# A change to a kernel

A Trainium2 kernel in raw Bass. Each change is traced through the code before it is run; then its result is given, and at the end why.

## The inputs

From the reference program:

~~~python
D_MODEL = 1024
BATCH = 1
SEQ = 256
DEPTH = 1
CHUNK = 64
PLE_DIM = 256
EPS = 1e-6
D_SGU = 1024
SGU_BLOCK = 128
SGU_HEADS = 8
SGU_HEAD_DIM = D_SGU // SGU_HEADS
D_CONV = 1024
CONV_WIDTH = 31
D_POOL = 1024
POOL_WINDOWS = (2, 4, 8, 16)
POOL_GROUPS = len(POOL_WINDOWS)
POOL_GROUP_DIM = D_POOL // POOL_GROUPS
N_BRANCH = 3
D_IN = 2 * D_SGU + 2 * D_CONV + D_POOL + N_BRANCH * D_MODEL
SPLITS = (2 * D_SGU, 2 * D_SGU + 2 * D_CONV, 2 * D_SGU + 2 * D_CONV + D_POOL)
D_FF = -(-8 * D_MODEL // (3 * 256)) * 256
HEAD_DIM = 64
N_HEADS_DIL = 8
N_HEADS_SB = 8
D_DIL = N_HEADS_DIL * HEAD_DIM
D_SB = N_HEADS_SB * HEAD_DIM
D_MIX = D_DIL + D_SB
DILATION_PATTERNS = ((128, 1), (512, 4), (2048, 16))
SB_BLOCK = 128
N_GROUPS = 4
EXPERTS_PER_GROUP = 8
N_EXPERTS = N_GROUPS * EXPERTS_PER_GROUP
TOP_K = 2
D_FF_EXPERT = D_MODEL // 2
MOE_BLOCK = 128
NORM_EPS = 1e-6
_drawn_inputs = setup_inputs
def setup_inputs(seed=0):
    out = dict(first_inputs(seed))
    for name, value in second_inputs(seed + 1).items():
        if name != "x":
            out[name + "_2"] = value
    return out
def setup_inputs(seed=0):
    import zlib
    import numpy as np
    out = dict(_drawn_inputs(seed))
    spreads = {}
    factors = {'g_sgu_v': 3.193,
     'b_sgu_v': 8.0,
     'b_dw': 3.369,
     'b_conv_ln': 6.66,
     'b_ada_2': 3.798,
     'g_mix_2': 8.0,
     'g_dil_out_2': 8.0,
     'g_sb_out_2': 8.0,
     'g_ffn_2': 8.0,
     'g_final_2': 2.873}
    for name, (base, spread) in spreads.items():
        noise = np.random.default_rng([zlib.crc32(name.encode()), seed]).standard_normal(out[name].shape)
        drawn = base * np.exp(spread * noise) if base else spread * noise
        out[name] = __import__('jax').numpy.asarray(drawn.astype(out[name].dtype))
    for name, factor in factors.items():
        out[name] = (out[name] * factor).astype(out[name].dtype)
    return out
~~~

## The kernel

This version passes the check below. Parts that the changes do not touch are left out, as marked.

~~~python
from contextlib import ExitStack
import numpy as np
import concourse.bass as bass
from concourse import mybir
F32 = mybir.dt.float32
F32R = mybir.dt.float32r
I32 = mybir.dt.int32
ALU = mybir.AluOpType
ACTF = mybir.ActivationFunctionType
AX = mybir.AxisListType.X
T = 256
D = 1024
NFF = 22
NE = 32
EPS = 1e-6
# ... lines 16 to 20 left out
def constants():
# ... lines 22 to 30 left out
    put("eps", np.full((128, 1), EPS))
# ... lines 32 to 37 left out
    put("mean", np.full((128, 128), 1.0 / D))
# ... lines 39 to 51 left out
    def wait_ge(self, sem, value):
        if value > self.seen.get(id(sem), 0):
            self.eng.wait_ge(sem, value)
            self.seen[id(sem)] = value
    def up(self, sem):
        n = self.count[id(sem)] = self.count.get(id(sem), 0) + 1
        self.latest = sem, n
        return sem
# ... lines 60 to 75 left out
def stream_plan():
    units, first = [], {}
    def plan(stage, name, half, r=slice(None), c=slice(None)):
        first.setdefault(stage, len(units))
        units.append(Unit(lambda I: I[name][0].reshape(-1, I[name].shape[-1])[r, c], half))
    def whole(stage, name, a):
        plan(stage, name, by_columns, c=slice(a, a + 256))
    def rows_of(stage, name, a, n):
        for j in range(n):
            for i in range(2):
                plan(stage, name, by_rows, slice(512 * i, 512 * i + 512), slice(a + 512 * j, a + 512 * j + 512))
# ... lines 87 to 102 left out
    def ada_unit():
        j, half = ADA_ORDER[len(ada) // 2], len(ada) % 2
        ada.append(len(units))
        plan("ada", "w_ada_2", None, slice(512 * half, 512 * half + 512), slice(512 * j, 512 * j + 512))
# ... lines 107 to 120 left out
    for c in range(11):
# ... lines 122 to 124 left out
        plan("wide", "w_ffn_out", by_rows, r=slice(256 * c, 256 * c + 256))
# ... lines 126 to 147 left out
           ("w_dw", 248), ("b_ada_2", 40))
N_COL = sum(n for _, n in COLUMNS)
EXPERT_WEIGHTS = []
for _x in range(NE + 1):
    if _x < NE:
# ... lines 153 to 158 stand in the diff
            return ctx.enter_context(nc.semaphore(name))
        ps = [ctx.enter_context(nc.psum_tensor(f"ps{i}", [128, 512], F32)) for i in range(8)]
        base = (nc.sbuf_base + 31) // 32 * 32
        def at(name, off, n, dt=F32, parts=128):
            assert base + 4 * (off + n) <= nc.sbuf_usable_end, (name, off, n)
            return nc.alloc_sbuf_tensor_at(name, [parts, n], dt, offset=base + 4 * off)[:, :]
        O_X, O_RAW, O_SPL, O_XA, O_XB, O_AR = 3456, 5504, 13696, 25984, 30080, 34176
        TOP = 53208
# ... lines 167 to 173 left out
        before, upto = c_("before"), c_("upto")
# ... lines 175 to 205 left out
        ADA = ar(0, 6144)
# ... lines 207 to 220 left out
        GATE = ADA[:, 5120:6144]
# ... lines 222 to 240 left out
        RING = ([at(f"ring{n}", TOP - 4096 - 4096 * n, 4096) for n in range(2)] +
                [at("ring2", O_RAW, 4096), at("ring3", O_XB, 4096), at("ring4", O_RAW + 4096, 4096)])
        for n in (1, 2, 3):
            RING.append(at(f"ring{n + 4}", O_SPL + 4096 * (w_out_units[n].n % NSP), 4096))
        RING.append(at("ring8", O_XA, 4096))
        SLOT = [r[:, 2048 * i:2048 * i + 2048] for r in RING for i in range(2)]
# ... lines 247 to 259 left out
        SE = [ar(512 + 256 * n, 256) for n in range(2)]
        SWT = [ar(6144 + 256 * n, 256) for n in range(2)]
        HS = [ar(6656 + 256 * n, 256) for n in range(2)]
        HE = [ar(10240 + 128 * n, 128) for n in range(2)]
        YP = [ar(8192 + 1024 * n, 1024) for n in range(2)]
# ... lines 265 to 271 stand in the diff
            NR += n
        def col(name, k):
            a = row_at[name][0] + k
            return COL[:, a:a + 1]
        def tap(k, c):
# ... lines 277 to 299 left out
        so4, so, soe = small(4), small(2), small(2)
# ... lines 301 to 303 left out
        d_ws, d_gmp, d_ada, d_gfp, d_p, d_wr, d_gfi, d_out = (sem(n) for n in (
            "d_ws", "d_gmp", "d_ada", "d_gfp", "d_p", "d_wr", "d_gfi", "d_out"))
# ... lines 306 to 313 left out
        (n_mm, tile0_mm, wsum_mm, mix_mm, mean_mm, pool_mm, wide_mm, xt_mm, mc_mm, mr_mm, sb_mm,
         sbs_mm, sv_mm, di_mm, dt_mm, dv_mm, os_mm, xo_mm, cb_mm, ss_mm, rt_mm, hn_mm, rk_mm, ov_mm, xg_mm, gu_mm,
         turn_mm, down_mm, y0_mm, y_mm) = (
            sem(n) for n in (
            "n_mm tile0_mm wsum_mm mix_mm mean_mm pool_mm wide_mm xt_mm mc_mm mr_mm sb_mm sbs_mm sv_mm "
            "di_mm dt_mm dv_mm os_mm xo_mm cb_mm ss_mm rt_mm hn_mm rk_mm ov_mm xg_mm gu_mm turn_mm down_mm y0_mm y_mm "
            ).split())
        (warm_ok, nsq_ok, dg_ok, v_ok, sig_ok, vs_ok, u_ok, z_ok, g_ok, sq_ok, crs_ok, silu_ok, vnorm_ok, ple_ok, post_ok,
         cond_ok, ffa_ok, pg_ok, hfa_ok, qkv_ok, mr_ok, sbe_ok, die_ok, osq_ok, hs_ok,
         rs_ok, hn_ok, ex_ok, xga_ok, hsa_ok, fin_ok) = (
            sem(n) for n in (
            "warm_ok nsq_ok dg_ok v_ok sig_ok vs_ok u_ok z_ok g_ok sq_ok crs_ok silu_ok vnorm_ok ple_ok post_ok cond_ok "
            "ffa_ok pg_ok hfa_ok qkv_ok mr_ok sbe_ok die_ok osq_ok hs_ok rs_ok hn_ok ex_ok xga_ok "
            "hsa_ok fin_ok "
            ).split())
        (blank_ok, rv_ok, vst_ok, vn_ok, glu_ok, tap_ok, cs_ok, wst_ok, tab_ok, mix_ok, pools_ok, cc_ok, cn_ok,
         bra_ok, brc_ok, brb_ok, az_ok, ada_ok, ffm_ok, mc_ok, pg2_ok, hf_ok, sbm_ok, sbw_ok, dim_ok, lt_ok,
         od_ok, ors_ok, xo_ok, cw_ok, sqa_ok, rsv_ok, route_ok, rk_ok, wl_ok, se_ok, sw_ok, xgv_ok, hsm_ok, he_ok,
         swt_ok, ypv_ok, so_ok) = (
# ... lines 333 to 335 left out
            "cw_ok sqa_ok rsv_ok route_ok rk_ok wl_ok se_ok sw_ok xgv_ok hsm_ok he_ok swt_ok ypv_ok so_ok "
            ).split())
        zero_ok = sem("zero_ok")
        bank_of, taken = {}, {}
# ... lines 340 to 354 left out
        for s, entry in enumerate(EXPERT_WEIGHTS):
            per_slot[place(s)] += 16
            slot_landed[entry] = per_slot[place(s)]
        def slot_of(entry):
            return place(EXPERT_WEIGHTS.index(entry))
        def tensor(e):
# ... lines 361 to 363 left out
            def bank(name):
                i = turn_at[0]
                while i in held:
                    i = (i + 1) % 8
                turn_at[0] = (i + 1) % 8
                bank_of[name] = i
                return i
            def claim(b):
                for s, n in free[b]:
                    w.wait_ge(s, n)
            def norm_tile(bb, n, tt, dg):
                w.wait_ge(dg_ok, 2 * n + tt + 1)
                for k in range(8):
                    o = (k % 2) * 256 + tt * 128
                    claim(bb[k // 2])
# ... lines 379 to 388 left out
            def fm_unit(v, name, xT, ready):
                u = units[v]
                H, L = k8(SPH[u.n % NSP]), k8(SPLO[u.n % NSP])
                b = bank(name)
                claim(b)
                for h in range(2):
                    c = slice(h * 128, h * 128 + 128)
# ... lines 396 to 403 left out
            def tm_part(stage, n, outs, xT, ready, tiles, done):
                u, i = units[first[stage] + n], n % 2
                H, L = k4(SPH[u.n % NSP]), k4(SPLO[u.n % NSP])
                for h in range(2):
                    w.wait_ge(lo_ok, 2 * u.n + h + 1)
                    for tt in tiles:
                        c = slice(tt * 128, tt * 128 + 128)
# ... lines 411 to 419 left out
            def tm_block(stage, j, xT, ready, part=(0, 1)):
                if 0 in part:
                    bb = [bank((stage, j, tt)) for tt in range(2)]
                    for b in bb:
                        claim(b)
# ... lines 425 to 428 left out
            def token_major(stage, xT, ready):
                bb = [bank((stage, j)) for j in range(4)]
                for b in bb:
                    claim(b)
# ... lines 433 to 438 left out
            def wide(v, bb, xT, start, stop, tiles=(0, 1)):
                u = units[v]
                H, L = k2(SPH[u.n % NSP]), k2(SPLO[u.n % NSP])
                for k in range(2):
                    w.wait_ge(lo_ok, 2 * u.n + k + 1)
                    for j in range(2 * tiles[0], 2 * tiles[-1] + 2):
                        cc, cn = slice((j // 2) * 128, (j // 2) * 128 + 128), slice((j % 2) * 512, (j % 2) * 512 + 512)
                        claim(bb[j])
# ... lines 447 to 452 left out
            def channel_mean(name, src):
                b = bank(name)
                claim(b)
                e.matmul(ps[b][:, 0:256], mean, src, start=True, stop=True).then_inc(w.up(mean_mm), 1)
                return b
            cb = bank("conv")
            held.add(cb)
            bb = [bank(("norm1", n)) for n in range(4)]
# ... lines 461 to 473 left out
            def wst_sums():
                w.wait_ge(wst_ok, 1)
                for i in range(2):
                    b = bank(("wsum", i))
                    claim(b)
# ... lines 479 to 481 left out
            def mix(i):
                b = bank(("mix", i))
                claim(b)
# ... lines 485 to 684 left out
            def sb_sums(g):
                w.wait_ge(sbm_ok, 5 * g + 5)
                for h in range(4):
                    b = bank(("sbs", g, h))
                    claim(b)
# ... lines 690 to 704 left out
            def values(name, P, V_, g):
                b = bank((name, g))
                claim(b)
# ... lines 708 to 713 left out
            def di_scores(g):
                w.wait_ge(qkv_ok, qkv_at[f"qd{g}"])
                w.wait_ge(qkv_ok, qkv_at[f"kd{g}"])
                for h in range(4 * g, 4 * g + 4):
                    b = bank(("di", h))
                    claim(b)
# ... lines 720 to 723 left out
            def di_turn(g):
                for h in range(4):
                    w.wait_ge(die_ok, 8 * g + 2 * h + 2)
                    b = bank(("dt", g, h))
                    claim(b)
# ... lines 729 to 732 left out
            def di_values(g):
                w.wait_ge(lt_ok, 4 * g + 4)
                b = bank(("den", g))
                claim(b)
# ... lines 737 to 740 left out
            def o_sum(kind, n):
                b = bank(("os", kind))
                claim(b)
# ... lines 744 to 748 left out
            def spread_gate(j):
                b = bank(("mr", j))
                claim(b)
                e.matmul(ps[b][:, :], ones, GATE[:, 512 * j:512 * j + 512], start=True, stop=True)\
                    .then_inc(w.up(mr_mm), 1)
                free[b] = [(mr_ok, j + 1)]
            def out_part(n, ks, start, stop):
                u = units[first["w_out_2"] + n]
                H, L = k8(SPH[u.n % NSP]), k8(SPLO[u.n % NSP])
                for h in range(2):
                    if start:
                        b = bank(("w_out_2", 2 * n + h))
                        claim(b)
                        held.add(b)
                    b = bank_of["w_out_2", 2 * n + h]
                    c = slice(h * 128, h * 128 + 128)
# ... lines 765 to 797 left out
            b = bank("cb")
            claim(b)
# ... lines 800 to 814 left out
            rb = [bank(("rt", tt)) for tt in range(2)]
            for b in rb:
                claim(b)
# ... lines 818 to 836 left out
            b = bank("ss")
            claim(b)
            w.wait_ge(sqa_ok, 6)
            for tt in range(2):
                c = slice(tt * 128, tt * 128 + 128)
# ... lines 842 to 847 left out
            for i in range(4):
                tt, half = i % 2, i // 2
                hb = bank(("hn", i))
                claim(hb)
# ... lines 852 to 860 left out
            yb = [bank(("y", j)) for j in range(4)]
            held.clear()
            held.update(yb)
            def turn_back(tt, half):
                claim(yb[2 * tt + half])
# ... lines 866 to 871 left out
            b = bank("rk")
            claim(b)
# ... lines 874 to 879 left out
            def gather(g):
                n = g % 2
                w.wait_ge(se_ok, 2 * g + 2)
                for i, k0 in enumerate((0, 4)):
                    b = bank(("xg", g, i))
                    claim(b)
# ... lines 886 to 893 left out
            def gate_up(x, quarters):
                g = x // 4
                if 0 in quarters:
                    b = bank(("gu", x))
                    claim(b)
                    held.add(b)
                b = bank_of["gu", x]
                for k in range(2 * quarters[0], 2 * quarters[-1] + 2):
                    w.wait_ge(xgv_ok if k < 4 else xga_ok, 4 * g + k % 4 + 1)
                    i = slot_of(("gu", x, k // 2))
                    w.wait_ge(slot_sem[i], slot_landed[("gu", x, k // 2)])
                    W = SLOT[i].rearrange("p (w k n) -> p w k n", w=2, k=2)
                    for q in range(4):
                        mm = e.matmul(ps[b][32 * q:32 * q + 32, 0:256], XG[g % 2][:, k, (x % 4) * 32:(x % 4) * 32 + 32],
                                      W[:, q // 2, k % 2, (q % 2) * 256:(q % 2) * 256 + 256], start=(k == 0),
                                      stop=(k == 7))
                    if k % 2:
                        mm.then_inc(w.up(gu_mm), 1)
# ... lines 912 to 978 stand in the diff
        def scalar(e):
            w = Seq(e)
            begun = [0]
            def warm(func):
                w.wait_ge(blank_ok, 1)
                w.wait_ge(warm_ok, w.n(warm_ok))
                e.activation(warmed, blank, func).then_inc(w.up(warm_ok), 1)
            def split_one():
# ... lines 987 to 989 left out
                for h in range(2):
                    if u.n >= NSP:
                        w.wait_ge(half_used, 2 * (u.n - NSP) + (h + 1 if u.same else 2))
                    e.activation(u.half(SPH[u.n % NSP], h), u.half(RAW[u.slot], h), ACTF.Copy).then_inc(w.up(hi_ok), 1)
# ... lines 994 to 996 left out
            def own():
                w.wait_ge(*w.latest)
            def root(ss, scale):
                own()
                return e.activation(ss, ss, ACTF.Sqrt, bias=c_("eps"), scale=scale)
            def diagonal(n, tt, ss, dg, inverted=None):
                w.wait_ge(rv_ok, inverted or 2 * n + tt + 1)
                e.activation(dg[:, 128 * tt:128 * tt + 128], ident, ACTF.Copy, scale=ss[:, tt:tt + 1])\
                    .then_inc(w.up(dg_ok), 1)
            def high(bank_name, dst, k0, scale):
                b = bank_of[bank_name]
                for k in range(k0, k0 + 2):
                    v = ps[b][:, (k - k0) * 256:(k - k0) * 256 + 256]
                    if scale:
                        e.activation(dst[0][:, k, :], v, ACTF.Copy, scale=scale(k)).then_inc(w.up(act_hi), 1)
                    else:
                        e.activation(dst[0][:, k, :], v, ACTF.Copy).then_inc(w.up(act_hi), 1)
# ... lines 1014 to 1016 left out
            for tt, d_x in enumerate((d_x0, d_x1)):
# ... lines 1018 to 1023 left out
                root(ss1[:, tt:tt + 1], 1.0 / D).then_inc(w.up(nsq_ok), 1)
# ... lines 1025 to 1056 left out
            def mix_high(i):
                w.wait_ge(mix_ok, 3 * i + 3)
                e.activation(XB[0][:, 2 * i:2 * i + 2, :], k2(ps[bank_of["mix", i]]), ACTF.Copy)\
                    .then_inc(w.up(act_hi), 1)
            for n in range(4):
# ... lines 1062 to 1066 left out
                if n == 0:
                    w.wait_ge(vn_ok, 2)
                    for tt in range(2):
                        e.activation(V[:, tt, :], V[:, tt, :], ACTF.Identity, bias=nb[:, tt:tt + 1],
                                     scale=mv[:, 2 * tt + 1:2 * tt + 2]).then_inc(w.up(vnorm_ok), 1)
# ... lines 1072 to 1074 left out
            for n in range(4):
# ... lines 1076 to 1078 left out
                e.activation(ZP[:, 2 * n:2 * n + 2, 16:272], k2(ps[bank_of["z", n]]), ACTF.Copy)\
# ... lines 1080 to 1095 left out
            def silu(c0):
                w.wait_ge(cn_ok, 2)
                for c in (c0, c0 + 1):
                    e.activation(CVO[:, c, :], CVO[:, c, :], ACTF.Silu, bias=col("b_conv_ln", c),
                                 scale=col("g_conv_ln", c)).then_inc(w.up(silu_ok), 1)
# ... lines 1101 to 1115 left out
            for n in range(4):
                e.activation(XB[0][:, 2 * n:2 * n + 2, :], CVO[:, 2 * n:2 * n + 2, :], ACTF.Copy)\
# ... lines 1118 to 1121 left out
            for n in range(4):
                w.wait_ge(half_used, 2 * units[first["pool_out"] + 3].n + 2)
                w.wait_ge(brb_ok, 2 * n + 2)
                e.activation(XA[0][:, 2 * n:2 * n + 2, :], k2(ps[bank_of["brb", n]]), ACTF.Copy)\
# ... lines 1126 to 1131 left out
            e.activation(PT[0], PR, ACTF.Copy).then_inc(w.up(act_hi), 1)
# ... lines 1133 to 1138 left out
            def post_root(p, tt, X0):
                w.wait_ge(x_ok, X0 + 4 * tt + 1)
                own()
                e.activation(ssp[p][:, tt:tt + 1], ss4[p][:, 2 * tt + 1:2 * tt + 2], ACTF.Sqrt, bias=sse[p][:, tt:tt + 1],
                             scale=1.0 / D).then_inc(w.up(post_ok), 1)
# ... lines 1144 to 1148 left out
            def norm_root(n, ss, tt, dg):
                root(ss[:, tt:tt + 1], 1.0 / D).then_inc(w.up(nsq_ok), 1)
# ... lines 1151 to 1172 left out
            for j in range(4):
                w.wait_ge(*ends[j])
                e.activation(PLE[:, j // 2, (j % 2) * 512:(j % 2) * 512 + 512], ps[bank_of["ple", j]][:, :], ACTF.Copy)\
                    .then_inc(w.up(ple_ok), 1)
            w.wait_ge(act_lo, part_at["norm2"] + 8)
            def ff_high(n):
                w.wait_ge(ffm_ok, lead(n))
                e.activation(FF[0][:, 2 * n:2 * n + 2, :], k2(ps[bank_of["fu", n]]), ACTF.Copy).then_inc(w.up(ffa_ok), 1)
# ... lines 1181 to 1199 left out
            def x2_high(tt):
                for half in range(2):
                    w.wait_ge(xt_mm, 2 * tt + half + 1)
                    e.activation(XB[0][:, 4 * half:4 * half + 4, 128 * tt:128 * tt + 128], k4(ps[bank_of["x2", tt, half]]),
                                 ACTF.Copy).then_inc(w.up(act_hi), 1)
# ... lines 1205 to 1219 left out
            def half_root(tt):
                w.wait_ge(rv_ok, 5)
                own()
                e.activation(ss3[:, tt:tt + 1], ss6[:, 2 * tt + 1:2 * tt + 2], ACTF.Sqrt, bias=sse3[:, tt:tt + 1],
                             scale=1.0 / D).then_inc(w.up(nsq_ok), 1)
# ... lines 1225 to 1248 left out
            for n in range(4):
                if n % 2 == 0:
                    w.wait_ge(n_mm, 13 + n)
                    for i in range(2):
                        k = 2 * n + 2 + i
                        e.activation(HF[:, k, :], ps[bank_of["norm3", n + 1]][:, 256 * i:256 * i + 256], ACTF.Identity,
                                     bias=MC[:, k:k + 1], scale=MC[:, 8 + k:9 + k]).then_inc(w.up(hfa_ok), 1)
# ... lines 1256 to 1258 left out
                e.activation(XB[0][:, 2 * n:2 * n + 2, :], HF[:, 2 * n:2 * n + 2, :], ACTF.Copy)\
                    .then_inc(w.up(act_hi), 1)
            def qk(kind):
# ... lines 1262 to 1264 left out
                e.activation(QK[kind[:2]][:, 2 * n:2 * n + 2, :], k2(ps[bank_of[kind]]), ACTF.Copy)\
                    .then_inc(w.up(qkv_ok), 1)
            def vv(kind):
                for tt in range(2):
                    w.wait_ge(*tm_end(kind, 0, tt))
                    e.activation(VV[kind][:, tt, :], ps[bank_of[kind, 0, tt]][:, :], ACTF.Copy)\
                        .then_inc(w.up(qkv_ok), 1)
            def sb_soft(g):
# ... lines 1273 to 1275 left out
                e.activation(LB[g], LB[g], ACTF.Exp, scale=-1.0).then_inc(w.up(sbe_ok), 1)
# ... lines 1277 to 1281 left out
            def di_soft(g):
                LC, hg = LB[g], 4 * g
                w.wait_ge(dim_ok, 7 * g + 7)
                for h in range(4):
                    for tt, o, n in ((0, 0, 128), (1, 128, 256)):
                        e.activation(LC[:, h, o:o + n], LC[:, h, o:o + n], ACTF.Exp,
                                     bias=mx3[:, tt, hg + h:hg + h + 1], scale=0.125).then_inc(w.up(die_ok), 1)
# ... lines 1289 to 1292 left out
            def spread_gate(j):
                w.wait_ge(mr_mm, j + 1)
                e.activation(GATE[:, 512 * j:512 * j + 512], ps[bank_of["mr", j]][:, :], ACTF.Copy)\
                    .then_inc(w.up(mr_ok), 1)
            def o_root(kind, n):
                w.wait_ge(os_mm, n + 1)
                v = ps[bank_of["os", kind]]
                e.activation(v[:, 256:512], v[:, 0:256], ACTF.Sqrt, bias=c_("eps"), scale=1.0 / 512)\
                    .then_inc(w.up(osq_ok), 1)
            def o_high(kind, n, g):
                w.wait_ge(ors_ok, 5 * n + 2 * g + 3)
                e.activation(XAO[kind][0][:, 2 * g:2 * g + 2, :], k2(ps[bank_of[kind + "v", g]]), ACTF.Copy)\
# ... lines 1305 to 1348 left out
            e.activation(rsx, ps[bank_of["ss"]][:, 0:2], ACTF.Sqrt, bias=c_("eps"), scale=1.0 / D)                .then_inc(w.up(rs_ok), 1)
            for i in range(4):
# ... lines 1351 to 1353 left out
                e.activation(HN[:, tt, 512 * half:512 * half + 512], ps[bank_of["hn", i]][:, :], ACTF.Copy,
                             scale=rsx[:, tt:tt + 1]).then_inc(w.up(hn_ok), 1)
# ... lines 1356 to 1359 left out
            def gather(g):
# ... lines 1361 to 1363 left out
                for k in range(4, 8):
                    e.activation(XG[g % 2][:, k, :], k4(ps[bank_of["xg", g, 1]])[:, k - 4, :], ACTF.Identity,
                                 bias=MC[:, 24 + k:25 + k], scale=MC[:, 32 + k:33 + k]).then_inc(w.up(xga_ok), 1)
            gather(0)
            spread_gate(1)
            for x in range(NE + 2):
                if x < NE:
                    w.wait_ge(gu_mm, 4 * x + 4)
                    if x >= 2:
                        w.wait_ge(turn_mm, x - 1)
                    e.activation(HS[x % 2][0:64, :], ps[bank_of["gu", x]][0:64, 0:256], ACTF.Silu)\
                        .then_inc(w.up(hsa_ok), 1)
                if x % 4 == 1 and x + 3 < NE:
# ... lines 1377 to 1379 left out
                    e.dma_start(GFI, I["g_final_2"].partition_broadcast(128)).then_inc(d_gfi, 16)
            warm(ACTF.Sqrt)
            def last_square(tt, nn):
                w.wait_ge(y_mm, NE + 2 * nn + tt)
                own()
# ... lines 1385 to 1391 stand in the diff
            for tt, nn in ((0, 0), (1, 0), (0, 1)):
                last_square(tt, nn)
# ... lines 1394 to 1403 stand in the diff
            def own():
                if w.latest:
                    w.wait_ge(*w.latest)
            def invert(ss, done):
                own()
# ... lines 1409 to 1412 left out
            def low(part, bank_name, dst, k0, scale, base=0):
                b = bank_of[bank_name]
                w.wait_ge(act_hi, part_at[part] + k0 - base + 2)
                for k in range(k0, k0 + 2):
                    v = ps[b][:, (k - k0) * 256:(k - k0) * 256 + 256]
                    own()
                    if scale:
                        e.scalar_tensor_tensor(out=dst[1][:, k, :], in0=v, scalar=scale(k), in1=dst[0][:, k, :],
# ... lines 1421 to 1423 left out
            def low_of(part, i, src, dst):
                k = slice(2 * i, 2 * i + 2)
# ... lines 1426 to 1429 left out
            def low_bank(part, i, b, dst):
                k = slice(2 * i, 2 * i + 2)
# ... lines 1432 to 1472 left out
            for tt in range(2):
                for nn in range(2):
                    own()
                    e.bn_stats(st[:, (tt * 2 + nn) * 6:(tt * 2 + nn) * 6 + 6],
                               V[:, tt, nn * 512:nn * 512 + 512]).then_inc(w.up(vst_ok), 1)
# ... lines 1478 to 1536 left out
            for g, (S_, width) in enumerate(zip((ZB, ZC, ZB, ZC), WIN)):
                k = slice(2 * g, 2 * g + 2)
# ... lines 1539 to 1609 left out
            e.memset(GATE, 0.0).then_inc(w.up(az_ok), 1)
            own()
            e.tensor_reduce(FOLD, ident.rearrange("p (q r) -> p r q", q=4), AX, ALU.add).then_inc(w.up(az_ok), 1)
            def post_gain(p, stage, grow, j, X0):
                tt, c, f = j // 2, slice((j % 2) * 512, (j % 2) * 512 + 512), ps[bank_of[stage, j]][:, :]
                w.wait_ge(post_ok, 6 * p + j + 1 + tt)
                own()
                if j % 2 == 0:
                    e.tensor_scalar(sse[p][:, tt:tt + 1], ss4[p][:, j:j + 1], 1.0 / D, EPS, ALU.mult, ALU.add)\
# ... lines 1619 to 1621 left out
            def post_add(p, stage, tt, X0):
# ... lines 1623 to 1625 left out
                for nn in range(2):
                    c, f = slice(nn * 512, nn * 512 + 512), ps[bank_of[stage, 2 * tt + nn]][:, :]
# ... lines 1628 to 1705 left out
            e.tensor_scalar(sse3, ss6.rearrange("p (t h) -> p t h", t=2)[:, :, 0], 1.0 / D, EPS, ALU.mult, ALU.add)\
# ... lines 1707 to 1871 left out
            def weights():
# ... lines 1873 to 1893 left out
            def gather(g):
# ... lines 1895 to 1903 left out
                if g == 0:
                    weights()
                if g >= 2:
                    w.wait_ge(turn_mm, 4 * (g - 1))
# ... lines 1908 to 1910 left out
                    e.tensor_scalar(XG[n][:, k, :], k4(ps[bank_of["xg", g, 0]])[:, k, :], MC[:, 32 + k:33 + k],
                                    MC[:, 24 + k:25 + k], ALU.mult, ALU.add).then_inc(w.up(xgv_ok), 1)
                for tt in range(2):
                    own()
                    e.tensor_tensor(SW[n][:, tt * 128:tt * 128 + 128].rearrange("p (x s) -> p x s", x=4),
# ... lines 1916 to 1923 stand in the diff
                    own()
                    e.tensor_reduce(over, WL[:, :, :].rearrange("p t n -> p (t n)"), AX, ALU.max)\
                        .then_inc(w.up(wl_ok), 1)
                    w.wait_ge(ov_mm, 1)
                    own()
                    e.tensor_scalar(left, ps[bank_of["ov"]][:, 0:1], 1.0, None, ALU.min).then_inc(w.up(wl_ok), 1)
                    own()
# ... lines 1931 to 1987 stand in the diff
            def split_one():
                u = split_order[begun[0]]
                begun[0] += 1
                for h in range(2):
                    w.wait_ge(hi_ok, 2 * u.n + h + 1)
# ... lines 1993 to 1998 left out
        def sync(e):
            w = Seq(e)
            def load(a, b):
                for v in range(a, b):
                    u = units[v]
                    if v == first["qs1"]:
                        w.wait_ge(half_used, 2 * units[wide_at[10]].n + 2)
                        for i in range(2):
                            e.dma_start(SLOT[i], I["gu"][0, i]).then_inc(slot_sem[i], 16)
# ... lines 2008 to 2025 left out
            for s, (kind, x, j) in enumerate(EXPERT_WEIGHTS):
# ... lines 2027 to 2047 left out
                    w.wait_ge(y0_mm, 1)
                elif old:
                    kind0, x0, j0 = EXPERT_WEIGHTS[old[-1]]
                    if kind0 == "gu":
                        w.wait_ge(gu_mm, 4 * x0 + j0 + 1)
# ... lines 2053 to 2063 stand in the diff
            block.vector(vector)
            block.gpsimd(gpsimd)
            block.sync(sync)
        general(nc, I, out, nc.values_load(FLAG[0:1, 0:1], min_val=0, max_val=1), d_out, HN, (MC[:, 32:40], MC[:, 24:32]),
                [bank_of["y", j] for j in range(4)], GATE, GFI, c_("eps"), ident, WL, RING, ps, (YP[1], k4(YP[0])))
        with nc.Block() as block:
            @block.sync
            def _(e):
                e.wait_ge(d_out, 64)
def general(nc, I, out, flag, d_out, HN, modulation, yb, gate, GFI, eps, ident, WL, ring, ps, room):
    TMP, HH = room
    HT, XS = k8(ring[4][:, 0:2048]), ring[4][:, 2048:4096].rearrange("p (t n) -> p t n", t=2)
    OUT, Y = (ring[i][:, 0:2048].rearrange("p (t n) -> p t n", t=2) for i in (5, 6))
    so, JUNK = ring[7][:, 0:2], ring[7][:, 1024:2048]
    half = [r[:, 2048 * i:2048 * i + 2048] for r in ring[0:3] for i in range(2)]
    S = [h.rearrange("p (w k n) -> p w k n", w=2, k=2) for h in half[0:4]]
    W = [h.rearrange("p (k n) -> p k n", k=4) for h in half[4:6]]
    gain, shift = modulation
    with ExitStack() as ctx:
# ... lines 2083 to 2085 left out
        with nc.If(flag > 0):
            nc.vector.memset(Y, 0.0)
            nc.all_engine_barrier()
            with nc.Block() as block:
                @block.sync
                def _(eng):
                    eng.wait_ge(d_out, 64)
# ... lines 2093 to 2109 left out
            with nc.Fori(0, NE) as x:
                with nc.Block() as block:
                    @block.sync
                    def _(eng):
                        for j, s in enumerate((s_0, s_0, s_1, s_1)):
                            eng.dma_start(half[j], I["gu"][bass.ds(x, 1), j].rearrange("a p n -> p (a n)")).then_inc(s, 16)
                        for j in range(2):
                            eng.dma_start(half[4 + j], I["dn"][bass.ds(x, 1), j].rearrange("a p n -> p (a n)"))\
# ... lines 2118 to 2155 left out
            with nc.Block() as block:
                @block.vector
                def _(eng):
# ... lines 2159 to 2163 left out
                    for tt in range(2):
                        eng.wait_ge(s_n, 2 * tt + 2)
                        eng.reciprocal(so[:, tt:tt + 1], so[:, tt:tt + 1]).then_inc(s_v, 1)
                        eng.wait_ge(s_v, 2 * tt + 5)
                        eng.scalar_tensor_tensor(out=OUT[:, tt, :], in0=XS[:, tt, :], scalar=so[:, tt:tt + 1], in1=GFI,
                                                 op0=ALU.mult, op1=ALU.mult).then_inc(s_v, 1)
                @block.scalar
                def _(eng):
                    for tt in range(2):
# ... lines 2173 to 2175 left out
                        eng.activation(JUNK, XS[:, tt, :], ACTF.Square, accum_out=so[:, tt:tt + 1]).then_inc(s_n, 1)
                        eng.wait_ge(s_n, 2 * tt + 1)
                        eng.activation(so[:, tt:tt + 1], so[:, tt:tt + 1], ACTF.Sqrt, bias=eps, scale=1.0 / D)\
                            .then_inc(s_n, 1)
                @block.sync
                def _(eng):
                    for tt in range(2):
                        eng.wait_ge(s_v, 2 * tt + 6)
                        eng.dma_start(out[0, 128 * tt:128 * tt + 128, :], OUT[:, tt, :]).then_inc(d_out, 16)
                    eng.wait_ge(d_out, 96)
def by_128(a):
    return a.reshape(-1, 128, a.shape[1]).transpose(1, 0, 2).reshape(128, -1)
def laid_out(inputs):
    I = {name: np.asarray(a) for name, a in inputs.items()}
# ... lines 2190 to 2192 left out
    gu = np.stack([I[n][0].reshape(NE, 4, 2, 128, 512) for n in ("w_gate_2", "w_up_2")], 2)
    out["gu"] = np.ascontiguousarray(gu.transpose(0, 1, 4, 2, 3, 5)).reshape(NE, 4, 128, 2048)
    out["dn"] = np.ascontiguousarray(I["w_down_2"][0].reshape(NE, 4, 128, 2, 512).transpose(0, 3, 2, 1, 4))\
        .reshape(NE, 2, 128, 2048)
# ... lines 2197 to 2201 left out
def kernel(**inputs):
# ... lines 2203 to 2205 left out
    arrays, I = {}, {}
    for name, a in laid_out(inputs).items():
        arrays[f"in_{name}"] = a = np.ascontiguousarray(a)
        I[name] = nc.dram_tensor(f"in_{name}", a.shape, mybir.dt.from_np(a.dtype), kind="ExternalInput").ap()
    cst, at = constants()
    arrays["in_cst"] = cst
    I["cst"] = nc.dram_tensor("in_cst", cst.shape, F32, kind="ExternalInput").ap()
    out = nc.dram_tensor("out_0", (1, T, D), F32, kind="ExternalOutput").ap()
# ... lines 2214 to 2216 left out
~~~

## The check

Each version is built for the chip and then run in the instruction-level simulator with its race detector on. The run must end, and the outputs must be finite and agree with the reference within bounds. A version can fail by a data race, a semaphore race, a deadlock, NaN or inf, wrong values, a read of memory that it has not written, or a refusal by the build. The simulator fills memory that was never written with NaN and refuses most reads of bytes that still belong to an earlier tile.

## Change 1, to the kernel above

~~~diff
--- before.py
+++ after.py
@@ -153,6 +153,7 @@
         EXPERT_WEIGHTS += [("gu", _x, q) for q in range(4)]
     if _x:
         EXPERT_WEIGHTS += [("dn", _x - 1, nn) for nn in range(2)]
+EXPERT_WEIGHTS[-8:] = EXPERT_WEIGHTS[-4:-2] + EXPERT_WEIGHTS[-8:-4] + EXPERT_WEIGHTS[-2:]
 def program(nc, I, out, const_at):
     with ExitStack() as ctx:
         def sem(name):
@@ -265,7 +266,7 @@
         o_xg = (const_at["dist"][0] + 7) // 8 * 8
         XG = [k8(at("xg0", o_xg, 1024)), k8(ar(7168, 1024))]
         GFI = at("gfi", o_xg, 1024)
-        JUNK, OUT = RING[4][:, 0:512], RING[5][:, 0:2048].rearrange("p (t n) -> p t n", t=2)
+        JUNK, OUT = RING[6][:, 0:512], RING[5][:, 0:2048].rearrange("p (t n) -> p t n", t=2)
         row_at, NR = {}, 0
         for name, n in COLUMNS:
             row_at[name] = NR, n
@@ -912,67 +913,86 @@
                 if 3 in quarters:
                     held.discard(b)
                     free[b] = [(hsm_ok, x + 1)]
-            def turn(x):
-                n, b = (x // 4) % 2, bank(("turn", x))
-                claim(b)
+            def turn_hidden(x, b):
                 w.wait_ge(hsm_ok, x + 1)
                 for j in range(2):
                     mm = e.transpose(ps[b][:, 64 * j:64 * j + 64], HS[x % 2][0:64, 128 * j:128 * j + 128],
                                      ident[0:64, 0:64])
+                return mm
+            def turn_weights(x, b):
+                n = (x // 4) % 2
                 w.wait_ge(sw_ok, 2 * (x // 4) + 2)
                 for tt in range(2):
                     o = tt * 128 + (x % 4) * 32
                     for q in range(4):
                         mm = e.matmul(ps[b][32 * q:32 * q + 32, 128 + 128 * tt:256 + 128 * tt], SW[n][:, o:o + 32], ident,
                                       start=True, stop=True)
-                mm.then_inc(w.up(turn_mm), 1)
+                return mm
+            def turn(x):
+                b = bank(("turn", x))
+                claim(b)
+                turn_hidden(x, b)
+                turn_weights(x, b).then_inc(w.up(turn_mm), 1)
                 free[b] = [(swt_ok, x + 1)]
-            def down(x):
-                bb = [bank(("dn", x, nn)) for nn in range(2)]
+            def down(x, nns=(0, 1)):
                 w.wait_ge(he_ok, x + 1)
-                for nn in range(2):
+                for nn in nns:
+                    b = bank(("dn", x, nn))
                     i = slot_of(("dn", x, nn))
                     W = k4(SLOT[i])
-                    claim(bb[nn])
+                    claim(b)
                     w.wait_ge(slot_sem[i], slot_landed[("dn", x, nn)])
                     for j in range(4):
-                        mm = e.matmul(ps[bb[nn]][32 * j:32 * j + 32, :], HE[x % 2][:, 32 * j:32 * j + 32],
+                        mm = e.matmul(ps[b][32 * j:32 * j + 32, :], HE[x % 2][:, 32 * j:32 * j + 32],
                                       W[:, 2 * (j % 2) + j // 2, :], start=True, stop=True)
                     mm.then_inc(w.up(down_mm), 1)
-                    free[bb[nn]] = [(ypv_ok, 2 * x + nn + 1)]
-            def scatter(x):
+                    free[b] = [(ypv_ok, 2 * x + nn + 1)]
+            def scatter(x, nns=(0, 1), tts=(0, 1)):
                 w.wait_ge(swt_ok, x + 1)
-                for nn in range(2):
+                for nn in nns:
                     w.wait_ge(ypv_ok, 2 * x + nn + 1)
-                    for tt in range(2):
+                    for tt in tts:
                         mm = e.matmul(ps[yb[tt * 2 + nn]][:, :], SWT[x % 2][:, tt * 128:tt * 128 + 128],
                                       YP[x % 2][:, nn * 512:nn * 512 + 512], start=False, stop=(x == NE - 1))
                         if x == NE - 1 or (nn and tt):
                             mm.then_inc(w.up(y_mm), 1)
             gather(0)
-            for x in range(NE + 2):
+            for x in range(NE - 1):
                 if x == 3:
                     b = bank("ov")
                     claim(b)
                     w.wait_ge(wl_ok, 2)
                     e.matmul(ps[b][:, 0:1], ones, over, start=True, stop=True).then_inc(w.up(ov_mm), 1)
                     free[b] = [(wl_ok, 3)]
-                if x < NE:
-                    gate_up(x, (0, 1))
+                gate_up(x, (0, 1))
                 if x == 0:
                     spread_gate(1)
-                if x == NE:
-                    turn(x - 1)
                 if x >= 2:
                     scatter(x - 2)
-                if x < NE:
-                    gate_up(x, (2, 3))
-                if 1 <= x < NE:
+                gate_up(x, (2, 3))
+                if x:
                     turn(x - 1)
-                if 1 <= x <= NE:
                     down(x - 1)
                 if x % 4 == 1 and x + 3 < NE:
                     gather(x // 4 + 1)
+            scatter(NE - 3)
+            turn(NE - 2)
+            down(NE - 2)
+            gate_up(NE - 1, (0,))
+            b = bank(("weights", NE - 1))
+            claim(b)
+            turn_weights(NE - 1, b).then_inc(w.up(turn_mm), 1)
+            free[b] = [(swt_ok, NE)]
+            scatter(NE - 2)
+            gate_up(NE - 1, (1, 2, 3))
+            b = bank(("turn", NE - 1))
+            claim(b)
+            turn_hidden(NE - 1, b).then_inc(w.up(turn_mm), 1)
+            down(NE - 1, (0,))
+            scatter(NE - 1, (0,), (0,))
+            down(NE - 1, (1,))
+            scatter(NE - 1, (0,), (1,))
+            scatter(NE - 1, (1,))
         split_order = [u for u in units if u.half]
         def next_split(v):
             return min(len(split_order), sum(u.half is not None for u in units[:v + 1]) + NSP - 1)
@@ -1385,7 +1405,7 @@
                 e.activation(JUNK, ps[bank_of["y", 2 * tt + nn]][:, :], ACTF.Square,
                              accum_out=so4[:, 2 * tt + nn:2 * tt + nn + 1]).then_inc(w.up(fin_ok), 1)
             def last_root(tt):
-                w.wait_ge(so_ok, 2 * tt + 1)
+                w.wait_ge(so_ok, tt + 3)
                 own()
                 e.activation(so[:, tt:tt + 1], so4[:, 2 * tt + 1:2 * tt + 2], ACTF.Sqrt, bias=soe[:, tt:tt + 1],
                              scale=1.0 / D).then_inc(w.up(fin_ok), 1)
@@ -1394,10 +1414,10 @@
             last_root(0)
             last_square(1, 1)
             last_root(1)
-            for tt in range(2):
-                w.wait_ge(so_ok, 9 if tt else 6)
-                e.activation(OUT[:, tt, 512:1024], OUT[:, tt, 512:1024], ACTF.Copy, scale=so[:, tt:tt + 1])\
-                    .then_inc(w.up(fin_ok), 1)
+            w.wait_ge(so_ok, 9)
+            e.activation(OUT[:, 1, 512:1024], OUT[:, 1, 512:1024], ACTF.Copy, scale=so[:, 1:2]).then_inc(w.up(fin_ok), 1)
+            own()
+            e.dma_start(out[0, 128:256, 512:1024], OUT[:, 1, 512:1024]).then_inc(d_out, 16)
         def vector(e):
             w = Seq(e)
             tapped = [0, 0, 0]
@@ -1916,8 +1936,36 @@
                                     SE[n][:, tt * 128:tt * 128 + 128].rearrange("p (x s) -> p x s", x=4),
                                     WC[:, tt, 4 * g:4 * g + 4].unsqueeze(2).broadcast_to((128, 4, 32)), ALU.mult)\
                         .then_inc(w.up(sw_ok), 1)
+            def inner(x):
+                h = HS[x % 2]
+                w.wait_ge(hsa_ok, x + 1)
+                own()
+                e.tensor_tensor(h[0:64, :], h[0:64, :], ps[bank_of["gu", x]][64:128, 0:256], ALU.mult)\
+                    .then_inc(w.up(hsm_ok), 1)
+            def hidden(y):
+                w.wait_ge(turn_mm, y + 1 if y < NE - 1 else NE + 1)
+                if y >= 2:
+                    w.wait_ge(down_mm, 2 * y - 2)
+                own()
+                e.tensor_copy(HE[y % 2], ps[bank_of["turn", y]][:, 0:128]).then_inc(w.up(he_ok), 1)
+            def scatter_weights(y, b, turned):
+                w.wait_ge(turn_mm, turned)
+                if y >= 2:
+                    w.wait_ge(y_mm, y - 1)
+                own()
+                e.tensor_copy(SWT[y % 2], ps[b][:, 128:384]).then_inc(w.up(swt_ok), 1)
+            def outputs(y):
+                w.wait_ge(mr_ok, 2)
+                for nn in range(2):
+                    c = slice(nn * 512, nn * 512 + 512)
+                    w.wait_ge(down_mm, 2 * y + nn + 1)
+                    if y >= 2:
+                        w.wait_ge(y_mm, y - 1)
+                    own()
+                    e.tensor_tensor(YP[y % 2][:, c], ps[bank_of["dn", y, nn]][:, :], GATE[:, c], ALU.mult)\
+                        .then_inc(w.up(ypv_ok), 1)
             gather(0)
-            for x in range(NE + 2):
+            for x in range(NE):
                 if x == 3:
                     own()
                     e.tensor_scalar(WL[:, :, :], RK[:, :, :], float(CAP), None, ALU.is_gt).then_inc(w.up(wl_ok), 1)
@@ -1931,57 +1979,47 @@
                     e.tensor_copy(FLAG[:, :], left).then_inc(w.up(wl_ok), 1)
                     own()
                     e.tensor_tensor(WL[:, :, :], WL[:, :, :], WC[:, :, :], ALU.mult).then_inc(w.up(wl_ok), 1)
-                if x < NE:
-                    h = HS[x % 2]
-                    w.wait_ge(hsa_ok, x + 1)
-                    own()
-                    e.tensor_tensor(h[0:64, :], h[0:64, :], ps[bank_of["gu", x]][64:128, 0:256], ALU.mult)\
-                        .then_inc(w.up(hsm_ok), 1)
-                if 1 <= x <= NE:
-                    y = x - 1
-                    w.wait_ge(turn_mm, y + 1)
-                    if y >= 2:
-                        w.wait_ge(down_mm, 2 * y - 2)
-                    own()
-                    e.tensor_copy(HE[y % 2], ps[bank_of["turn", y]][:, 0:128]).then_inc(w.up(he_ok), 1)
-                    if y >= 2:
-                        w.wait_ge(y_mm, y - 1)
-                    own()
-                    e.tensor_copy(SWT[y % 2], ps[bank_of["turn", y]][:, 128:384]).then_inc(w.up(swt_ok), 1)
-                    w.wait_ge(mr_ok, 2)
-                    for nn in range(2):
-                        c = slice(nn * 512, nn * 512 + 512)
-                        w.wait_ge(down_mm, 2 * y + nn + 1)
-                        own()
-                        e.tensor_tensor(YP[y % 2][:, c], ps[bank_of["dn", y, nn]][:, :], GATE[:, c], ALU.mult)\
-                            .then_inc(w.up(ypv_ok), 1)
+                if x < NE - 1:
+                    inner(x)
+                if x >= 1:
+                    hidden(x - 1)
+                    scatter_weights(x - 1, bank_of["turn", x - 1], x)
+                    outputs(x - 1)
                 if x % 4 == 1 and x + 3 < NE:
                     gather(x // 4 + 1)
+            scatter_weights(NE - 1, bank_of["weights", NE - 1], NE)
+            inner(NE - 1)
+            hidden(NE - 1)
+            outputs(NE - 1)
             w.wait_ge(d_gfi, 16)
-            def last_gain(tt, nn, squares):
+            def last_gain(tt, nn):
                 c = slice(nn * 512, nn * 512 + 512)
-                w.wait_ge(fin_ok, squares)
-                if nn == 0:
-                    own()
-                    e.tensor_scalar(soe[:, tt:tt + 1], so4[:, 2 * tt:2 * tt + 1], 1.0 / D, EPS, ALU.mult, ALU.add)\
-                        .then_inc(w.up(so_ok), 1)
+                w.wait_ge(y_mm, NE + 2 * nn + tt)
                 own()
                 e.tensor_tensor(OUT[:, tt, c], ps[bank_of["y", 2 * tt + nn]][:, :], GFI[:, c], ALU.mult)\
                     .then_inc(w.up(so_ok), 1)
-            def last_scale(tt):
-                own()
-                e.tensor_scalar(OUT[:, tt, 0:512], OUT[:, tt, 0:512], so[:, tt:tt + 1], None, ALU.mult)\
+            def last_mean(tt):
+                w.wait_ge(fin_ok, tt + 1)
+                own()
+                e.tensor_scalar(soe[:, tt:tt + 1], so4[:, 2 * tt:2 * tt + 1], 1.0 / D, EPS, ALU.mult, ALU.add)\
                     .then_inc(w.up(so_ok), 1)
-            last_gain(0, 0, 1)
-            last_gain(1, 0, 2)
-            last_gain(0, 1, 3)
+            def last_scale(tt, nn):
+                c = slice(nn * 512, nn * 512 + 512)
+                own()
+                e.tensor_scalar(OUT[:, tt, c], OUT[:, tt, c], so[:, tt:tt + 1], None, ALU.mult).then_inc(w.up(so_ok), 1)
+            last_gain(0, 0)
+            last_gain(1, 0)
+            for tt in range(2):
+                last_mean(tt)
+            last_gain(0, 1)
+            last_gain(1, 1)
             w.wait_ge(fin_ok, 4)
             invert(so[:, 0:1], so_ok)
-            last_scale(0)
-            last_gain(1, 1, 5)
+            last_scale(0, 0)
             w.wait_ge(fin_ok, 6)
             invert(so[:, 1:2], so_ok)
-            last_scale(1)
+            last_scale(1, 0)
+            last_scale(0, 1)
         def gpsimd(e):
             w = Seq(e)
             begun = [0]
@@ -2053,11 +2091,10 @@
                     else:
                         w.wait_ge(down_mm, 2 * x0 + j0 + 1)
                 e.dma_start(SLOT[i], I[kind][x, j]).then_inc(slot_sem[i], 16)
-            for tt in range(2):
-                for nn in range(2):
-                    c = slice(nn * 512, nn * 512 + 512)
-                    w.wait_ge(*((fin_ok, 7 + tt) if nn else (so_ok, 7 + 3 * tt)))
-                    e.dma_start(out[0, 128 * tt:128 * tt + 128, c], OUT[:, tt, c]).then_inc(d_out, 16)
+            for tt, nn, scaled in ((0, 0, 8), (1, 0, 10), (0, 1, 11)):
+                c = slice(nn * 512, nn * 512 + 512)
+                w.wait_ge(so_ok, scaled)
+                e.dma_start(out[0, 128 * tt:128 * tt + 128, c], OUT[:, tt, c]).then_inc(d_out, 16)
         with nc.Block() as block:
             block.tensor(tensor)
             block.scalar(scalar)
~~~

### Trace

1. Hunks in order.
- `EXPERT_WEIGHTS[-8:]`: dn 30 now precedes gu 31; slot order changes.
- `JUNK` moves from `RING[4]` to `RING[6]`.
- Tensor: `turn` is split; `down` and `scatter` take halves; expert 31 is peeled, with a new bank `("weights", 31)`; `turn_mm` ends at 33.
- Scalar: `last_root` waits `so_ok >= tt + 3`; one Copy remains, plus one output DMA.
- Vector: helpers `inner`, `hidden`, `scatter_weights`, `outputs`; peeled tail; `last_gain` waits on `y_mm` instead of `fin_ok`; new order of `so_ok`.
- Sync: three output DMAs at `so_ok` 8, 10, 11.

2. Weight order. The old last eight were gu31 q0..3, dn30 0..1, dn31 0..1. `[-4:-2]` is dn30, `[-8:-4]` is gu31, `[-2:]` is dn31. The new order dn30, gu31, dn31 matches the tensor tail `down(30)`, `gate_up(31)`, `down(31)`. `slot_landed` and `slot_of` derive from the list. Slot reuse waits `gu_mm >= 4*x0+j0+1` or `down_mm >= 2*x0+j0+1`; both counters still rise in expert order. `place` is left out, so the slot numbers cannot be formed.

3. `turn_mm`. `turn(0..29)` in the loop give 1..30, `turn(30)` gives 31, the weights part 32, the hidden part 33. `scatter_weights(31, ..., NE)` waits 32 and `hidden(31)` waits `NE + 1` = 33. Both match. The scalar Silu for x=31 waits `turn_mm >= 30`, which is `turn(29)`, the last reader of `HS[1]`. That write is ordered.

4. Does the tail deadlock? Tensor `scatter(29)` needs `swt_ok` 30 and `ypv_ok` 60, given by vector trip x=30 after `down(29)` in tensor trip 30. `turn(30)` needs `hsm_ok` 31 from `inner(30)`. Vector trip 31 runs `hidden(30)` (`turn_mm` 31, `down_mm` 58), `scatter_weights(30)` (`y_mm` 29), and `outputs(30)` (`down_mm` 61, 62). `scatter(30)` needs `swt_ok` 31 and `ypv_ok` 62, both from that trip. `scatter_weights(31)` needs `turn_mm` 32 and `y_mm` 30 from `scatter(29)`. `inner(31)` follows `gu_mm` 128 through `hsa_ok` 32. `down(31, (0,))` waits `he_ok` 32. Each wait is met by an earlier producer, so no cycle shows. The final `turn` bank gets no `free` entry; it matters only if the rotation returns to it. Four `y` banks are held, four rotate, and only two `bank` calls follow, so it is not reused.

5. `y_mm` in the tail. `scatter(x)` gives x+1 up to x=30 (31). Then (tt0,nn0) gives 32, (tt1,nn0) 33, (tt0,nn1) 34, (tt1,nn1) 35, which is `NE + 2*nn + tt`. The order of increments is kept.

6. `so_ok`. The body of `invert` is partly left out; the old waits 6, 7, 9, 10 fit one increment per call. New counts: gain(0,0)=1, gain(1,0)=2, mean(0)=3, mean(1)=4, gain(0,1)=5, gain(1,1)=6, invert0=7, scale(0,0)=8, invert1=9, scale(1,0)=10, scale(0,1)=11. `last_root` waits 3 and 4, the scalar Copy waits 9, sync waits 8, 10, 11. All agree. `fin_ok`: squares 1, 2, 3, root0 4, square(1,1) 5, root1 6, Copy 7. `last_mean` waits 1 and 2; the inverts wait 4 and 6. `d_out` still reaches 64 from three sync DMAs and one scalar DMA, the latter behind `own()` on `fin_ok` 7.

7. Are the two readers of a `y` bank still kept apart? Scalar:
`w.wait_ge(y_mm, NE + 2 * nn + tt)` then `e.activation(JUNK, ps[bank_of["y", 2 * tt + nn]][:, :], ACTF.Square, ...)`.
Vector, before the change: `w.wait_ge(fin_ok, squares)`, so the gain read began after the Square of that bank had completed. After the change:
`w.wait_ge(y_mm, NE + 2 * nn + tt)` then `e.tensor_tensor(OUT[:, tt, c], ps[bank_of["y", 2 * tt + nn]][:, :], GFI[:, c], ALU.mult)`.
Both engines now read the whole bank, all four quadrants, released by the same `y_mm` value.

8. Bank by bank.
- y0, (0,0): scalar waits `y_mm` 32 and its own last instruction. Vector waits `y_mm` 32, `d_gfi` and `outputs(31)`. No `fin_ok` wait precedes `last_gain(0, 0)`, and no `so_ok` wait precedes `last_square(0, 0)`. Is there an indirect chain? Vector's `outputs(31)` waits `down_mm` 64 from the tensor engine, which waits on nothing from the scalar tail. The `d_gfi` DMA is issued before the squares. No edge exists in either direction.
- y2, (1,0): the same with `y_mm` 33; `fin_ok` 2 is waited only in `last_mean(1)`, after the gain.
- y1, (0,1): vector has seen `fin_ok` 2, but the Square is `fin_ok` 3. Scalar issues it without a `so_ok` wait. Unordered.
- y3, (1,1): the Square follows `last_root(0)`, which waits `so_ok` 3; the gain is `so_ok` 6 and has seen only `fin_ok` 2. Both are released by `y_mm` 35. Unordered, and likely to overlap in time.

9. Does read against read count? The Trainium skill, "PSUM — Partial Sum Buffer", states that two different engines on one bank and quadrant at once raise `PSUM_COLLISION`, a ScalarE read with a VectorE read included, and that colliding readers mostly get wrong data. The removed `fin_ok` waits were the guard for exactly this pair. The missing order is structural on all four banks and does not depend on the schedule.

10. Tensor writes against these reads. `scatter(31, (0,), (1,))` writes y2 while y0 is read, and `scatter(31, (1,))` writes y1 and y3. These are different banks, and each reader waits for the last matmul into its bank. The weights bank is read by `scatter_weights(31)` after `turn_mm` 32, and `free[b] = [(swt_ok, NE)]` guards its reuse.

11. `JUNK` in `RING[6][:, 0:512]` covers the start of `SLOT[13]`. Could the first Square overwrite weights still in use? At `y_mm` 32, `down(31, (1,))` now comes later in the tensor stream, so the slot of dn31 half 1 is still live. Whether that slot is 13 depends on `place`, which is left out; nothing is concluded. The same holds for `OUT` in `RING[5]`, though `last_gain(0, 0)` follows `down_mm` 64 through `outputs(31)`, which closes that side.

12. `SWT[1]` is overwritten by `scatter_weights(31)` after `y_mm` 30, the end of `scatter(29)`. `YP[1]` is overwritten in `outputs(31)` behind the same value. `HE[1]` waits `down_mm` 60, the end of `down(29)`. These reuses are ordered.

13. Weighing. The semaphore counts, the slot order and the wait graph of the tail hold. The one fault shown by printed lines is the ScalarE and VectorE reads of each `y` bank with no order between them, first at bank y0 at `y_mm` 32. The `JUNK` slot stays open and would be a race as well. A pass needs a detector that ignores read pairs on a PSUM bank. The forecast is a data race in the form of a PSUM bank conflict.

Verdict before the run: it fails with a data race (chance of passing: 14 in 100).

### Result

The version failed with a data race.

~~~text
PsumBankConflict: PSUM bank conflict (core 0): DVE READ(ps2) and the earlier Activation READ(ps2) both use PSUM bank 2, partitions 0-31, and nothing orders them: the earlier instruction is Activation instruction #501 and engine DVE is only synchronized with Activation instructions through #499.
Prior Instruction I-8375 : ACT Activation wait:S[warm_ok]>=7 out=[dt.float32@ring6_126_set:[[4096, 128], [1, 512]], dt.float32@SM_52_set+484:[[600, 128], [1, 1]]] in=[dt.float32@ps2_set:[[512, 128], [1, 512]], 0, 1, 0] func=ActivationFunctionType.Square  update:S[fin_ok]++1
Current Instruction I-10562 : DVE TensorTensor wait:S[ypv_ok]>=64 out=[dt.float32@ring5_125_set:[[4096, 128], [1, 512]]] in=[dt.float32@ps2_set:[[512, 128], [1, 512]], dt.float32@gfi_153_set:[[1024, 128], [1, 512]]] op=AluOpType.mult  update:S[so_ok]++1
~~~

## Trying a fix

Step 8 found this. Bank 2 is `ps2`; Activation #501 is a Square ending in `fin_ok`, the DVE TensorTensor at `ypv_ok` 64 is `last_gain(0, 0)`, and DVE knows Activation only through #499. Each gain needs its own bank's Square count: `fin_ok` 1, 2, 3, 5.

~~~diff
--- before.py
+++ after.py
@@ -1994,4 +1994,5 @@
             w.wait_ge(d_gfi, 16)
             def last_gain(tt, nn):
+                w.wait_ge(fin_ok, 1 + tt + 2 * nn + tt * nn)
                 c = slice(nn * 512, nn * 512 + 512)
                 w.wait_ge(y_mm, NE + 2 * nn + tt)
~~~

Each gain now starts after the Square of its bank, on all four banks. No cycle arises: `last_root(0)` needs `so_ok` 3, which follows only `fin_ok` 1 and 2, and the gain at `fin_ok` 5 comes after `last_mean(1)`. No `so_ok` count moves. The open risk is `JUNK` in `RING[6]` over weights still live at `y_mm` 32; `place` is left out, so that may show next. A pass is likelier. Chance of passing: 85 in 100.

The patched version passed the check.

The pass confirms that a `fin_ok` wait before each gain removes the conflict (the patched version was not run on a chip), and that the check finds no race on `JUNK` in `RING[6]`. The patch cures the fault. It gives up the release of the gains by `y_mm` alone; that wait stays, now redundant. A `so_ok` wait before a Square could order a pair the other way, not run. The three later waits were not tested alone.

## Why change 1 failed

The rule comes from the Trainium skill, "PSUM — Partial Sum Buffer": two engines may not use one bank and quadrant at once, two reads included. In the original kernel the two reads of each `y` bank were ordered by `w.wait_ge(fin_ok, squares)`. By that page a chip would raise `PSUM_COLLISION` and mostly read wrong data whenever the two reads overlap (not run).

The trace in hindsight. Steps 7 to 9 decided it, and they hold. Step 6 inferred one increment per `invert` from the old waits; step 2 and step 11 rested on the left-out `place`. The patched version keeps `JUNK` in `RING[6]` and passed, so the check found no race behind the doubt of step 11, though the slot numbers stay unprinted. The peeled tail, the slot order and the `so_ok` counts are unchanged in it and passed too. The first result also settles step 13: the detector counts read pairs. The conflicts on the other three banks were not reported by any run.

To carry over. When a wait before a PSUM read is moved from another reader's semaphore to the matmul's semaphore, check whether a second engine reads or writes the same bank and quadrant with nothing left to order its access against this read; the removed wait may have been what kept the two readers apart.
